# A change to a kernel

A Trainium2 kernel in raw Bass. Each change is traced through the code before it is run; then its result is given, and at the end why.

## The inputs

From the reference program:

~~~python
D_MODEL = 1024
BATCH = 1
SEQ = 128
DEPTH = 2
DEC_BATCH = 1
DEC_SEQ = 512
PAST_LEN = 128
GRID_W = 64
Q_BLOCK = 128
ROPE_BASE = 10000.0
NORM_EPS = 1e-6
HA = 4
DA = 64
HB = 4
NOPE = 64
ROPE_B = 32
VB = 128
Q_LORA = 192
KV_LORA = 128
HC = 8
NC = 64
W_LORA = 64
A_LORA = 64
G_LORA = 128
WKV_LN_EPS = 64e-5
WKV_DECAY_SCALE = 0.606531
HD = 8
PD = 64
G_SSM = 2
NS = 64
CHUNK = 128
D_INNER = HD * PD
CONV_CH = D_INNER + 2 * G_SSM * NS
F_FF = 2816
A_COLS = 3 * HA * 2 * DA
B_COLS = Q_LORA + KV_LORA + ROPE_B
C_COLS = 3 * HC * NC + 2 * W_LORA + 2 * A_LORA + G_LORA
D_COLS = D_INNER + CONV_CH + HD
MIX_WIDTH = HA * 2 * DA + HB * VB
kernel_name = 'hybrid_diffusion_trunk_step'
~~~

The reference program's inputs, by name, type and shape:

~~~text
x_prompt: float32 [1, 128, 1024]
x_sample: float32 [1, 512, 1024]
cache_l0_k: float32 [1, 4, 128, 128]
cache_l0_v: float32 [1, 4, 128, 128]
cache_l0_ckv: float32 [1, 128, 128]
cache_l0_kpe: float32 [1, 128, 32]
state_l1_wkv_fwd: float32 [1, 8, 64, 64]
state_l1_wkv_bwd: float32 [1, 8, 64, 64]
state_l1_ssm_fwd: float32 [1, 8, 64, 64]
state_l1_ssm_bwd: float32 [1, 8, 64, 64]
c: float32 [1, 1024]
c_ctx: float32 [1024]
ada_w_0: float32 [1024, 6144]
ada_b_0: float32 [6144]
norm1_0: float32 [1024]
norm2_0: float32 [1024]
ffn_up_0: float32 [1024, 5632]
ffn_conv_w_0: float32 [3, 5632]
ffn_conv_b_0: float32 [5632]
ffn_down_0: float32 [2816, 1024]
l0_w_in: float32 [1024, 1888]
l0_lambda_q1: float32 [64]
l0_lambda_k1: float32 [64]
l0_lambda_q2: float32 [64]
l0_lambda_k2: float32 [64]
l0_subln: float32 [128]
l0_q_norm: float32 [192]
l0_w_uq: float32 [192, 384]
l0_kv_norm: float32 [128]
l0_w_ukv: float32 [128, 768]
l0_w_out: float32 [1024, 1024]
ada_w_1: float32 [1024, 6144]
ada_b_1: float32 [6144]
norm1_1: float32 [1024]
norm2_1: float32 [1024]
ffn_up_1: float32 [1024, 5632]
ffn_conv_w_1: float32 [3, 5632]
ffn_conv_b_1: float32 [5632]
ffn_down_1: float32 [2816, 1024]
l1_w_in: float32 [1024, 3208]
l1_mu: float32 [1920]
l1_w0: float32 [2, 512]
l1_w2: float32 [2, 64, 512]
l1_a0: float32 [2, 512]
l1_a2: float32 [2, 64, 512]
l1_g2: float32 [128, 512]
l1_k_k: float32 [512]
l1_k_a: float32 [512]
l1_r_k: float32 [8, 64]
l1_ln_w: float32 [512]
l1_ln_b: float32 [512]
l1_conv_w: float32 [3, 768]
l1_conv_b: float32 [768]
l1_A_log: float32 [2, 8]
l1_dt_bias: float32 [2, 8]
l1_D: float32 [2, 8]
l1_gnorm: float32 [512]
l1_w_out: float32 [1024, 1024]
norm_f: float32 [1024]
~~~

## The kernel

This version passes the check below. Parts that the changes do not touch are left out, as marked.

~~~python
import math
from contextlib import ExitStack
import numpy as np
import concourse.bass as bass
from concourse import mybir
F32 = mybir.dt.float32
F32R = mybir.dt.float32r
ALU = mybir.AluOpType
ACT = mybir.ActivationFunctionType
AXX = mybir.AxisListType.X
P = 128
D = 1024
KT = D // P
NL, NP_, NPAST = 512, 128, 128
NT = NL + NP_
# ... lines 16 to 32 left out
def param_columns():
    at, n = {}, 0
    for name, w in ([("cond", 2 * KT)] +
# ... lines 36 to 43 left out
    return at, n
def const_columns():
    at, n = {}, 0
    for name, w in (("ident", P), ("blk", P), ("rotA", P), ("rotB", P), ("cosA", NL), ("sinA", NL),
                    ("cosB", NL), ("sinB", NL), ("gmask", 2 * P), ("wmask", 2 * P), ("wlev", 12 * 64),
                    ("id64", 64), ("reset65", 650), ("reset", NT), ("selh", 8 * P), ("selr", 4 * P)):
        at[name] = (n, w)
        n += w
    return at, n
def build(nc, t_in, t_out):
    PC, NPAR = param_columns()
    CC, NCON = const_columns()
    ctx = ExitStack()
    with ctx:
        def sb(name, n, dt=F32):
            return ctx.enter_context(nc.sbuf_tensor(name, [P, n], dt))
        def sem(name):
            return ctx.enter_context(nc.semaphore(name))
        ps_all = ctx.enter_context(nc.psum_tensor("ps", [P, 8 * 512], F32))
        def bank(b, n=512, p0=0, p1=P):
            return ps_all[p0:p1, 512 * b:512 * b + n]
        place = {}
        def placed(name, n):
            place[name] = -(-nc.sbuf_base // 32) * 32
            return sb(name, n)
        def rounded(name, over, at, n):
            return nc.alloc_sbuf_tensor_at(name, [P, n], F32R, offset=place[over] + 4 * at)
        ring = placed("ring", RING * SLOT)
        h_b = sb("h", KT * NT)
        merged_b = placed("merged", KT * NT)
        par = sb("par", NPAR)
        mods = sb("mods", 2 * 96)
        geff = sb("geff", 4 * 16)
        ones = sb("ones", P)
        ident = sb("ident", P)
        blk = sb("blk", P)
# ... lines 80 to 86 stand in the diff
            def take(n):
                a = work[:, pos[0]:pos[0] + n]
                pos[0] += n
                assert pos[0] <= WN, (pos[0], WN)
                return a
            return take
        take0 = area(0)
        hn_b = take0(KT * NT)
        W0 = KT * NT
        def tile(buf, t, a=0, b=NT, n=NT):
            return buf[:, t * n + a:t * n + b]
        h = lambda t, a=0, b=NT: tile(h_b, t, a, b)
        hn = lambda t, a=0, b=NT: tile(hn_b, t, a, b)
        merged = lambda t, a=0, b=NT: tile(merged_b, t, a, b)
        def pc(name, i=0, w=1, p0=0, p1=P):
            return par[p0:p1, PC[name] + i:PC[name] + i + w]
        blocks = []
        def kblock(src, c0, c1):
            return [(src[:, c0:c1].rearrange("(k p) c -> p k c", p=P), KT, 0, c1 - c0, c1 - c0)]
        IN_CUTS = [(c, c + 256) for c in range(1920, 2944, 256)] + [(2944, 3208)] + \
            [(c, min(c + 256, 1920)) for c in range(0, 1920, 256)]
        def plan():
            def ada(l, b):
                blocks.append(("ada", kblock(t_in[f"ada_w_{l}"], 512 * b, 512 * b + 512)))
            for l in range(2):
                if l == 0:
                    for b in range(ADA_FIRST):
                        ada(0, b)
                win = t_in[f"l{l}_w_in"]
                cuts = ((0, 512), (512, 1024), (1536, 1888), (1024, 1536)) if l == 0 else \
                    IN_CUTS
                for a, b in cuts:
                    blocks.append(("win", kblock(win, a, b)))
                if l == 0:
                    for n in range(ADA_FIRST, 24):
                        ada(n // 12, n % 12)
# ... lines 123 to 146 left out
        S = {}
        def sg(name):
            if name not in S:
                S[name] = sem(name)
            return S[name]
        phase = sem("phase_left")
        phase_no = [0, 0, 0, 0]
        def leave_phase(eng, who):
            phase_no[who] += 1
            eng.drain().then_inc(phase, 1)
            eng.wait_ge(phase, 4 * phase_no[who])
        PE_, ACT_, DVE_, POOL_ = range(4)
        class Chain:
            def __init__(self, eng, name):
                self.eng, self.sem, self.n = eng, sg(name), 0
            def __call__(self, ins):
                self.n += 1
                ins.then_inc(self.sem, 1)
                self.eng.wait_ge(self.sem, self.n)
        def mm(pe, out, lhsT, rhs, first=True, last=True):
            return pe.matmul(out, lhsT, rhs, start=first, stop=last)
        def project(pe, pair, lhs, rhs, nk, p1=P, toks=SEG, p0=0, before=None):
            for k in range(nk):
                if before is not None:
                    before(k)
                for a, b in toks:
                    ins = mm(pe, ps_all[p0:p1, 1024 * pair + a:1024 * pair + b], lhs(k), rhs(k, a, b),
                             k == 0, k == nk - 1)
            return ins
        def pair_ap(pair, a=0, b=NT, p0=0, p1=P):
            return ps_all[p0:p1, 1024 * pair + a:1024 * pair + b]
        def spair(pair, a=0, b=NT, p0=0, p1=P):
            o = 1024 * pair + 512 - NT // 2
            return ps_all[p0:p1, o + a:o + b]
        def project_split(pe, pair, wh, wl, xh, xl, nk, before=None, p1=P):
            for k in range(nk):
                if before is not None:
                    before(k)
                for w, x in ((wh, xh), (wh, xl), (wl, xh)):
                    for a, b in HALF:
                        ins = mm(pe, spair(pair, a, b, 0, p1), w(k), x(k, a, b), k == 0 and w is wh and x is xh,
                                 k == nk - 1 and w is wl)
# ... lines 189 to 195 stand in the diff
                ada_w[n] = next_block(pe)
# ... lines 197 to 204 stand in the diff
        def ada_turn(pe, n):
            pe.wait_ge(sg("ada_rowed"), n + 1)
# ... lines 207 to 217 stand in the diff
            dve.tensor_tensor(mods[:, 8 * n:8 * n + 8].rearrange("p (m c) -> p m c", c=2),
                              bank(ada_cols_bank(n), 8).rearrange("p (m c) -> p m c", c=2),
                              pc(f"ada_b{l}", 4 * b, 4).unsqueeze(2).to_broadcast([P, 4, 2]), ALU.add)\
                .then_inc(sg("ada_taken"), 1)
        def ada_gain(dve, l, i, ch):
            md = mods[:, 96 * l:96 * l + 96].rearrange("p (m c) -> p m c", c=2)
            g = geff[:, 16 * (2 * l + i):16 * (2 * l + i) + 16].rearrange("p (m c) -> p m c", c=2)
            ch(dve.tensor_scalar(g, md[:, 24 * i + 8:24 * i + 16, :], 1.0, None, ALU.add))
            ch(dve.tensor_tensor(g, g, pc(f"norm{i + 1}{l}", 0, KT).unsqueeze(2).to_broadcast([P, KT, 2]), ALU.mult))
        def mod(l, part, t, c):
            o = 96 * l + 2 * (8 * part + t) + c
            return mods[:, o:o + 1]
        def norm_square(act, n, t, base=None):
            if base is not None:
                act.wait_ge(sg("res_done"), base + t + 1)
            if t >= 2:
                act.wait_ge(sg("norm_sum"), 8 * n + t - 1)
            act.activation(tile(sqb, t % 2), h(t), ACT.Square).then_inc(sg("norm_sq"), 1)
        def norm_act(act, n, shift, nt=KT, split=False, meanwhile=None):
            act.wait_ge(sg("norm_sum"), 8 * n + 8)
            act.activation(stat[:, 0:NT], pair_ap(3), ACT.Sqrt, bias=small[:, 16:17], scale=1.0 / D)\
                .then_inc(sg("norm_root"), 1)
            if meanwhile is not None:
                meanwhile()
            if shift is not None:
                for t in range(nt):
                    act.wait_ge(sg("norm_scaled"), 8 * n + t + 1)
                    if split:
                        act.activation(xh(t, 0, NL), hn(t, 0, NL), ACT.Identity, bias=shift(t, 0))
                        act.activation(xh(t, NL, NT), hn(t, NL, NT), ACT.Identity, bias=shift(t, 1)).then_inc(sg("x_hi"), 1)
                        continue
                    act.activation(hn(t, 0, NL), hn(t, 0, NL), ACT.Identity, bias=shift(t, 0)).then_inc(sg("hn_half"), 1)
                    act.activation(hn(t, NL, NT), hn(t, NL, NT), ACT.Identity, bias=shift(t, 1)).then_inc(sg("hn_ready"), 1)
        def norm_sum(pe, n, t):
            pe.wait_ge(sg("norm_sq"), 8 * n + t + 1)
            for a, b in SEG:
                ins = mm(pe, pair_ap(3, a, b), ones[:, :], tile(sqb, t % 2, a, b), t == 0, t == KT - 1)
            ins.then_inc(sg("norm_sum"), 1)
        def norm_dve(dve, n, gain, ch, out=hn, shift=None, layer=0, meanwhile=None):
            dve.wait_ge(sg("norm_root"), n + 1)
            ch(dve.reciprocal(stat[:, NT:2 * NT], stat[:, 0:NT]))
            if meanwhile is not None:
                meanwhile()
            for t in range(KT):
                dve.scalar_tensor_tensor(out(t, 0, NL), h(t, 0, NL), gain(t, 0), stat[:, NT:NT + NL], ALU.mult, ALU.mult)
                dve.scalar_tensor_tensor(out(t, NL, NT), h(t, NL, NT), gain(t, 1), stat[:, NT + NL:2 * NT],
# ... lines 264 to 269 left out
        def norm_lo(dve, t, shift, layer):
            dve.wait_ge(sg("x_hi"), KT * layer + t + 1)
            for c, (a, b) in enumerate(SEG):
                ins = dve.scalar_tensor_tensor(xl(t, a, b), hn(t, a, b), shift(t, c), xh(t, a, b).bitcast(F32),
                                               ALU.add, ALU.subtract)
# ... lines 275 to 278 left out
        def residual_dve(dve, base, gate, ch, pair_ap=pair_ap, between=None):
            for m in range(KT):
# ... lines 281 to 283 left out
                dve.scalar_tensor_tensor(h(m, 0, NL), pair_ap(m % 2, 0, NL), gate(m, 0), h(m, 0, NL), ALU.mult, ALU.add)
                dve.scalar_tensor_tensor(h(m, NL, NT), pair_ap(m % 2, NL, NT), gate(m, 1), h(m, NL, NT),
                                         ALU.mult, ALU.add).then_inc(sg("res_done"), 1)
# ... lines 287 to 304 left out
        def conv3_dve(dve, acc, psrc, w0, w2, ch, final=None):
            for i, (a, b) in enumerate(SEG):
                ch(dve.scalar_tensor_tensor(acc(a + 1, b), psrc(a, b - 1), w0, acc(a + 1, b), ALU.mult, ALU.add))
            for i, (a, b) in enumerate(SEG):
                ins = dve.scalar_tensor_tensor(acc(a, b - 1), psrc(a + 1, b), w2, acc(a, b - 1), ALU.mult, ALU.add)
# ... lines 310 to 314 left out
        assert W0 + (FT + 4) * NT + 2 * SLOT <= WN
# ... lines 316 to 320 left out
        gh_conv, gh_stat = rounded("g_hi_conv", "work", W0 + FT * NT, 4 * NT), rounded("g_hi_stat", "stat", 0, 2 * NT)
# ... lines 322 to 385 left out
        def cw(l, tap, t):
            return pc(f"ffn_w{l}", tap * 2 * FT + t)
        def ffn_act(act, l):
            for m in range(FT):
                for half in range(2):
# ... lines 391 to 394 left out
                    act.activation(tile(cacc, 2 * (m % 2) + half), spair(n % 2), ACT.Identity,
                                   bias=pc(f"ffn_b{l}", half * FT + m), scale=cw(l, 1, half * FT + m))\
# ... lines 397 to 401 left out
                act.activation(a, a, ACT.Silu).then_inc(sg("gate_silu"), 1)
# ... lines 403 to 446 left out
        def stats_act(act, planned):
            i, c, items = planned
            for srcs, mat, scale, eps, outs in items:
# ... lines 450 to 457 left out
                act.activation(stat[:, (i % 2) * NT:(i % 2) * NT + NT], pair_ap(3), ACT.Sqrt,
                               bias=small[:, eps:eps + 1], scale=scale).then_inc(sg("st_root"), 1)
                i += 1
        def stats_pe(pe, planned):
            i, c, items = planned
            for srcs, mat, scale, eps, outs in items:
                if i >= 1:
                    pe.wait_ge(sg("st_root"), i)
                for j, (src, kk) in enumerate(srcs):
                    pe.wait_ge(sg("st_sq"), c + 1)
                    for a, b in SEG:
                        ins = mm(pe, pair_ap(3, a, b), mat[0:kk, :], sqb[0:kk, (c % 2) * NT + a:(c % 2) * NT + b],
# ... lines 470 to 473 left out
        def stats_dve(dve, planned, ch):
            i, c, items = planned
            for srcs, mat, scale, eps, outs in items:
                dve.wait_ge(sg("st_root"), i + 1)
                st = stat[:, (i % 2) * NT:(i % 2) * NT + NT]
                ch(dve.reciprocal(st, st))
# ... lines 480 to 489 left out
        pr_b, dT_b, dTp_b = tk(2 * 2 * NT), tk(2 * 5 * 512), tk(2 * P)
# ... lines 491 to 497 left out
        NEGLAM, SUB8 = 24, 25
        def rope(dve, x, x_raw, psum, cos, sin, ch, p0=0, p1=P, done=None):
            ch(dve.tensor_tensor(rt_b[p0:p1, :], psum, sin[p0:p1, :], ALU.mult))
            ch(dve.tensor_tensor(x, x, cos[p0:p1, :], ALU.mult))
            ins = dve.tensor_tensor(x, x, rt_b[p0:p1, :], ALU.add)
# ... lines 503 to 507 left out
        def mix0_pe(pe):
# ... lines 509 to 547 left out
            mm(pe, bank(6, 2), ones[0:64, :], small[0:64, 26:28]).then_inc(sg("lam_sum"), 1)
        low_norms = plan_stats([
            ([(tile(qd_b, 0), P), (qd_b[0:64, NT:2 * NT], 64)], ones, 1.0 / QL, 16,
             [(tile(qd_b, 0), tile(qd_b, 0), pc("q_norm", 0), P),
              (qd_b[0:64, NT:2 * NT], qd_b[0:64, NT:2 * NT], pc("q_norm", 1, 1, 0, 64), 64)]),
            ([(sqb[:, 0:NT] if False else merged(0), P)], ones, 1.0 / KVL, 16,
             [(merged(0), merged(0), pc("kv_norm"), P)])])
        def mix0_act(act):
            n = 0
            for m in range(8):
                act.wait_ge(sg("m0_prod"), n + 1)
                if m < 4:
                    act.activation(q(m), pair_ap(n % 3), ACT.Copy, scale=DA ** -0.5).then_inc(sg("m0_copied"), 1)
                else:
                    act.activation(kk_(m - 4, 0, NL), pair_ap(n % 3, 0, NL), ACT.Copy)
                    act.activation(kk_(m - 4, KP0, NK), pair_ap(n % 3, NL, NT), ACT.Copy).then_inc(sg("m0_copied"), 1)
                n += 1
            for i in range(4):
                act.wait_ge(sg("m0_prod"), n + 1)
                pp = n % 3
                if i == 0:
                    act.activation(tile(qd_b, 0), pair_ap(pp), ACT.Copy).then_inc(sg("m0_copied"), 1)
                elif i == 1:
                    act.activation(qd_b[0:64, NT:2 * NT], pair_ap(pp, 0, NT, 0, 64), ACT.Copy).then_inc(sg("m0_copied"), 1)
                elif i == 2:
                    act.activation(merged(0), pair_ap(pp), ACT.Copy).then_inc(sg("m0_copied"), 1)
                else:
                    act.activation(kpe_b[0:QK, 0:NL], pair_ap(pp, 0, NL, 0, QK), ACT.Copy)
                    act.activation(kpe_b[64:QK, KP0:NK], pair_ap(pp, NL, NT, 64, QK), ACT.Copy).then_inc(sg("m0_copied"), 1)
# ... lines 577 to 585 left out
            act.activation(small[:, 28:30], bank(6, 2), ACT.Exp).then_inc(sg("lam_exp"), 1)
        def mix0_dve(dve, ch):
# ... lines 588 to 601 left out
            dve.tensor_tensor(small[0:64, 26:28], lp[:, :, 0], lp[:, :, 1], ALU.mult).then_inc(sg("lam_prod"), 1)
            lam_init = 0.8 - 0.6 * math.exp(0.0)
            dve.wait_ge(sg("lam_exp"), 1)
            ch(dve.tensor_tensor(small[:, NEGLAM:NEGLAM + 1], small[:, 29:30], small[:, 28:29], ALU.subtract))
            ch(dve.tensor_scalar(small[:, NEGLAM:NEGLAM + 1], small[:, NEGLAM:NEGLAM + 1], -lam_init, None, ALU.add))
            ch(dve.tensor_scalar(small[:, SUB8:SUB8 + 1], pc("subln"), 1.0 - lam_init, None, ALU.mult))
        def att_units():
            return [(hd, qt) for hd in range(4) for qt in range(5)]
        def att_pe(pe, g):
            maps = 2 - g
            units = att_units()
            x = f"att{g}_"
            def scores(u):
                hd, qt = units[u]
                for s in range(maps):
                    i = maps * u + s
                    if i >= 2:
                        pe.wait_ge(sg(x + "exp"), i - 1)
# ... lines 620 to 622 left out
                    if qt < 4:
                        mm(pe, pair_ap(i % 2, 0, 512), lhs, key(0, 512))
                        ins = mm(pe, pair_ap(i % 2, 512, 640), lhs, key(512, 640))
                    else:
                        ins = mm(pe, pair_ap(i % 2, 0, P), lhs, key(KP0, NK))
                    ins.then_inc(sg(x + "scores"), 1)
            def transposes(u):
                hd, qt = units[u]
                pe.wait_ge(sg(x + "probs"), u + 1)
# ... lines 632 to 635 left out
                pb = pr_b[:, (u % 2) * 2 * NT:(u % 2) * 2 * NT + NT]
                for kt in range(5 if qt < 4 else 1):
                    ins = pe.transpose(bank(4)[:, P * kt:P * kt + P] if kt < 4 else bank(5, P), pb[:, P * kt:P * kt + P],
                                       ident[:, :])
# ... lines 640 to 650 left out
            for u in range(len(units) + 2):
                n = ADA_FIRST + 10 * g + u // 2
                if u % 2 == 0 and 2 <= u <= len(units):
                    ada_turn(pe, n - 1)
                if u < len(units):
                    scores(u)
                    ada_products(pe, n, range(4 * (u % 2), 4 * (u % 2) + 4))
                if 1 <= u <= len(units):
                    transposes(u - 1)
                if u >= 2 and units[u - 2][1] == 4:
                    values(units[u - 2][0])
        def att_act(act, g):
            maps = 2 - g
            units = att_units()
            x = f"att{g}_"
            for u in range(len(units) + 2):
                if u < len(units):
                    hd, qt = units[u]
                    w = NT if qt < 4 else P
                    for s in range(maps):
                        i = maps * u + s
                        act.wait_ge(sg(x + "max"), i + 1)
                        if u >= 2:
                            act.wait_ge(sg(x + "turned"), u - 1)
                        pb = pr_b[:, (u % 2) * 2 * NT + s * NT:(u % 2) * 2 * NT + s * NT + w]
                        c = 32 + (i % 4)
                        act.activation(pb, pair_ap(i % 2, 0, w), ACT.Exp, bias=small[:, c:c + 1],
                                       accum_out=small[:, c + 4:c + 5]).then_inc(sg(x + "exp"), 1)
                if 1 <= u <= len(units):
                    hd, qt = units[u - 1]
                    act.wait_ge(sg(x + "turned"), u)
                    if hd >= 2:
                        act.wait_ge(sg(x + "values"), hd - 1)
                    o = (hd % 2) * 2560
                    if qt < 4:
                        dst = dT_b[:, o:o + 2560].rearrange("p (k q) -> p k q", k=5)
                        act.activation(dst[:, 0:4, P * qt:P * qt + P], bank(4).rearrange("p (k q) -> p k q", k=4), ACT.Copy)
                        act.activation(dst[:, 4, P * qt:P * qt + P], bank(5, P), ACT.Copy).then_inc(sg(x + "turned_out"), 1)
                    else:
                        act.activation(dTp_b[:, (hd % 2) * P:(hd % 2) * P + P], bank(4, P), ACT.Copy)\
                            .then_inc(sg(x + "turned_out"), 1)
                if u >= 2 and units[u - 2][1] == 4:
                    hd = units[u - 2][0]
                    act.wait_ge(sg(x + "values"), hd + 1)
                    act.activation(merged(4 * g + hd, 0, NL), bank(6), ACT.Copy)
                    act.activation(merged(4 * g + hd, NL, NT), bank(5)[:, P:2 * P], ACT.Copy).then_inc(sg(x + "out"), 1)
        def att_dve(dve, g, ch):
# ... lines 698 to 731 stand in the diff
            for hd in range(4):
                if hd >= 2:
                    pe.wait_ge(sg("u0_copied"), hd - 1)
                for a, b in SEG:
                    mm(pe, pair_ap(hd % 2, a, b, 0, QK), wuq[:, QK * hd:QK * hd + QK], tile(qd_b, 0, a, b), True, False)
                    ins = mm(pe, pair_ap(hd % 2, a, b, 0, QK), wuq[0:64, 384 + QK * hd:384 + QK * hd + QK],
                             qd_b[0:64, NT + a:NT + b], False, True)
                ins.then_inc(sg("u0_prod"), 1)
            for hd in range(4):
                pe.wait_ge(sg("u0_copied"), hd + 3)
                for a, b in ((0, 512), (512, NK)):
                    ins = mm(pe, pair_ap(hd % 2, a, b, 0, 64), wukv[:, 192 * hd:192 * hd + 64], ckv_b[:, a:b])
                ins.then_inc(sg("u0_prod"), 1)
            for tt in range(6):
                pe.wait_ge(sg("u0_copied"), tt + 7)
                vcols = wukv[:, :].rearrange("p (h c) -> p h c", h=4)[:, :, 64:192]
                mm(pe, bank(2 * (tt % 2)), ckv_b[:, P * tt:P * tt + P], vcols).then_inc(sg("u0_prod"), 1)
            for hd in range(4):
                pe.wait_ge(sg("u0_copied"), 14)
                if hd >= 2:
                    pe.wait_ge(sg("u0_roped"), hd - 1)
                mm(pe, bank(4 + hd % 2, 512, 0, QK), rotB[0:QK, 0:QK], q_b[0:QK, NT * hd:NT * hd + NL]).then_inc(sg("u0_rot"), 1)
        def up0_act(act):
            for hd in range(4):
                act.wait_ge(sg("u0_prod"), hd + 1)
                act.activation(q_b[0:QK, NT * hd:NT * hd + NT], pair_ap(hd % 2, 0, NT, 0, QK), ACT.Copy,
                               scale=QK ** -0.5).then_inc(sg("u0_copied"), 1)
            for hd in range(4):
                act.wait_ge(sg("u0_prod"), hd + 5)
                act.activation(k_b[0:64, NK * hd:NK * hd + NK], pair_ap(hd % 2, 0, NK, 0, 64), ACT.Copy)\
                    .then_inc(sg("u0_copied"), 1)
            for tt in range(6):
                act.wait_ge(sg("u0_prod"), tt + 9)
                act.activation(v_b[:, 512 * tt:512 * tt + 512], bank(2 * (tt % 2)), ACT.Copy).then_inc(sg("u0_copied"), 1)
        def up0_pool(pool):
# ... lines 767 to 774 left out
        CB = WN - 15 * NT - 3 * 512
# ... lines 776 to 805 left out
        dt_raw, dt_sel = stat[0:8, 0:NT], stat[0:8, NT:NT + 104]
# ... lines 807 to 838 left out
        def p1_taps(n):
            _, _, i = p1_dst(n)
            if n < 10:
                return pc("conv_w", i), pc("conv_w", 6 + i), pc("conv_w", 12 + i), pc("conv_b", i)
            return (small[:, MUH + i:MUH + i + 1], small[:, MU1 + i:MU1 + i + 1], small[:, MUH + i:MUH + i + 1], 0.0)
# ... lines 844 to 850 left out
        def mix1_act(act):
            act.activation(small[0:40, EXPA:EXPA + 1], pc("A_log", 0, 1, 0, 40), ACT.Exp).then_inc(sg("exp_A"), 1)
            act.wait_ge(sg("mu_ready"), 1)
            for n in range(26):
# ... lines 855 to 864 left out
                if 13 <= n < 13 + len(SILU_N):
                    act.wait_ge(sg("p1_done"), 10)
                    buf, t, _ = p1_dst(SILU_N[n - 13])
                    act.activation(tile(buf, t), tile(buf, t), ACT.Silu).then_inc(sg("p1_silu"), 1)
# ... lines 869 to 871 left out
        spa, dA, cumA = sqb[:, 0:NT], sqb[:, NT:2 * NT], stat[:, 0:NT]
        def softplus_start_dve(dve):
            dve.scalar_tensor_tensor(spa[0:104, :], dq_b[0:104, :], -1.0, dq_b[0:104, :], ALU.mult, ALU.max).then_inc(sg("sp_abs"), 1)
        def decay_dve(dve, ch):
# ... lines 876 to 878 left out
            ch(dve.tensor_tensor(dq_b[0:104, :], dq_b[0:104, :], spa[0:104, :], ALU.add))
            dve.wait_ge(sg("exp_A"), 1)
            ch(dve.tensor_scalar(dA[0:40, :], dq_b[0:40, :], small[0:40, EXPA:EXPA + 1], -1.0, ALU.mult, ALU.mult))
            ch(dve.tensor_tensor_scan(cumA[0:40, :], c_reset[0:40, :], dA[0:40, :], 0.0, ALU.mult, ALU.add))
# ... lines 883 to 885 left out
            dve.tensor_tensor(c3(dq_b, 32, 40), c3(dq_b, 32, 40), c3(cumA, 32, 40)[:, :, P - 1:P].to_broadcast([8, 5, P]),
                              ALU.add).then_inc(sg("dq_ready"), 1)
        def mix1_dve(dve, ch):
            ch(dve.tensor_scalar(small[:, MUH:MUH + 15], pc("mu", 0, 15), 0.5, None, ALU.mult))
            ch(dve.tensor_scalar(small[:, KA1:KA1 + 4], pc("k_a", 0, 4), -1.0, 1.0, ALU.mult, ALU.add))
            ch(dve.tensor_tensor(small[:, DSUM:DSUM + 4], pc("Dskip", 0, 4), pc("Dskip", 4, 4), ALU.add))
            dve.tensor_scalar(small[:, MU1:MU1 + 15], pc("mu", 0, 15), -1.0, 1.0, ALU.mult, ALU.add).then_inc(sg("mu_ready"), 1)
            ch(dve.memset(dq_b[:, :], 0.0))
            ch(dve.memset(dt_sel, 0.0))
            for i in range(4):
                ch(dve.tensor_copy(dt_sel[:, 32 * i:32 * i + 8], ident[0:8, 0:8]))
            c = 0
            for n in range(26):
# ... lines 899 to 903 left out
                elif n == 10:
# ... lines 905 to 907 left out
                    for i in range(4):
                        ins = dve.tensor_scalar(dq_b[32 * i:32 * i + 8, :], spair(n % 3, 0, NT, 32 * i, 32 * i + 8),
                                                pc("dt_bias", 0, 1, 32 * i, 32 * i + 8), None, ALU.add)
# ... lines 911 to 937 left out
        def ssd_prep_dve(dve, ch):
            for t in range(4):
                ch(dve.tensor_scalar(merged(4 + t), tile(xs_b, t), small[:, DSUM + t:DSUM + t + 1], None, ALU.mult))
# ... lines 941 to 948 left out
        def ssd_prep_pe(pe):
            pe.wait_ge(sg("dq_ready"), 1)
            pe.wait_ge(sg("p1_silu"), 10)
            for c in range(5):
# ... lines 953 to 955 left out
                for t in range(4):
                    pe.transpose(bank(b0)[:, P * t:P * t + P], tile(xs_b, t, P * c, P * c + P), ident[:, :])
                pe.transpose(bank(b0 + 1)[:, 0:P], bc_b[:, P * c:P * c + P], ident[:, :])
                pe.transpose(bank(b0 + 1)[:, P:P + 104], dq_b[0:104, P * c:P * c + P], ident[0:104, 0:104])\
# ... lines 960 to 1013 left out
        def ssd_dve(dve, ch):
# ... lines 1015 to 1049 left out
            def back(u):
# ... lines 1051 to 1054 left out
                for g in range(2):
                    y3 = merged_b[:, (4 + 2 * g) * NT:(6 + 2 * g) * NT].rearrange("p (t n) -> p t n", n=NT)[:, :, P * c:P * c + P]
                    ch(dve.tensor_tensor(y3, y3, bank(5 + g, 256).rearrange("p (t n) -> p t n", n=P), ALU.add))
# ... lines 1058 to 1063 left out
                else:
                    dve.tensor_tensor(S3, S3, bank(7, 256).rearrange("p (r t) -> p r t", t=64), ALU.add)\
# ... lines 1066 to 1075 left out
        od_norm = plan_stats([([(merged(4 + t), P) for t in range(4)], ones, 1.0 / 512, 16,
                               [(merged(4 + t), merged(4 + t), pc("gnorm", t), P) for t in range(4)])])
# ... lines 1078 to 1089 left out
        en_b, agx_b, km_b = stat[:, 0:650], sqb[:, 0:NT], sqb[:, NT:2 * NT]
# ... lines 1091 to 1158 left out
        def wkv_pe(pe):
            for j in range(4):
# ... lines 1161 to 1163 left out
                for a, b in SEG:
                    ins = mm(pe, pair_ap(2 * (j % 2), a, b), blk[:, :], sqb[:, NT * (j % 2) + a:NT * (j % 2) + b])
                ins.then_inc(sg("wkv_ss"), 1)
            pe.wait_ge(sg("wkv_kk"), 4)
            for kind, n, i in wkv_order():
# ... lines 1169 to 1185 left out
                elif kind == "bktok":
                    banks = claim(pe, kind, n, i), claim(pe, kind, n, i, 1)
                    c0, c1 = HALF5[i]
                    for c in range(c0, c1):
                        for e in range(2):
                            p0, p1 = ROWS[e]
                            ins = pe.transpose(bank(banks[e])[:, 64 * (c - c0):64 * (c - c0) + 64], BK[p0:p1, c, e:e + 2, :],
                                               ident[p0:p1, p0:p1])
                    ins.then_inc(sg("wkv_bktok"), 1)
                elif kind == "vt":
                    to = claim(pe, kind, n, i)
                    for w in range(4 * i, min(4 * i + 4, 11)):
                        at = (8 + j) * NT + 64 * (w - 1)
                        ins = pe.transpose(bank(to)[:, P * (w - 4 * i):P * (w - 4 * i) + P], work[:, CB + at:CB + at + P], ident[:, :])
                    ins.then_inc(sg("wkv_vt"), 1)
                elif kind == "atok":
                    banks = claim(pe, kind, n, i), claim(pe, kind, n, i, 1)
                    c0, c1 = HALF5[i]
                    for c in range(c0, c1):
                        for e in range(2):
                            p0, p1 = ROWS[e]
                            at = 1344 * (n % 2) + 64 + P * c - 64 * e
                            ins = pe.transpose(bank(banks[e])[:, 64 * (c - c0):64 * (c - c0) + 64], AR_b[p0:p1, at:at + P],
                                               ident[p0:p1, p0:p1])
# ... lines 1210 to 1224 left out
                elif kind == "x0":
# ... lines 1226 to 1229 left out
                    for c in range(c0, c1):
                        for e in range(2):
                            p0, p1 = ROWS[e]
                            ins = mm(pe, bank(to)[p0:p1, 64 * (c - c0):64 * (c - c0) + 64], XT_(n)[p0:p1, c, :], ident[p0:p1, p0:p1])
# ... lines 1234 to 1322 left out
        def wkv_root_act(act, j):
# ... lines 1324 to 1326 left out
            act.activation(stat[:, NT * (j % 2):NT * (j % 2) + NT], pair_ap(2 * (j % 2)), ACT.Sqrt, bias=small[:, 17:18])\
# ... lines 1328 to 1390 left out
        def wkv_dve(dve, ch):
            for at, name in ((0, "w0"), (8, "a0")):
                ch(dve.tensor_scalar(hb_b[:, at:at + 8], pc(name, 0, 8), 0.5, None, ALU.mult))
            ch(dve.tensor_scalar(hb_b[:, 16:20], pc("k_a", 0, 4), 0.5, None, ALU.mult))
            ch(dve.tensor_scalar(hb_b[:, 20:24], pc("k_a", 0, 4), -0.5, 1.0, ALU.mult, ALU.add))
# ... lines 1396 to 1399 left out
            for j in range(4):
                dve.tensor_scalar(merged(j), k_(j), pc("k_k", j), None, ALU.mult).then_inc(sg("wkv_kx"), 1)
            for j in range(4):
                dve.wait_ge(sg("wkv_root"), j + 1)
                st = stat[:, NT * (j % 2):NT * (j % 2) + NT]
                ch(dve.reciprocal(st, st))
# ... lines 1406 to 1410 left out
            for kind, n, i in wkv_order():
# ... lines 1412 to 1415 left out
                if kind == "scan":
                    dve.wait_ge(sg("wkv_sw"), 2 * n + 2)
                    dve.tensor_tensor_scan(cum_b[:, :], c_reset2[:, :], swx_b[:, :], 0.0, ALU.mult, ALU.add)\
                        .then_inc(sg("wkv_scan"), 1)
                elif kind == "prod":
                    dve.wait_ge(sg("wkv_km"), n + 1)
                    ch(dve.scalar_tensor_tensor(agx_b[:, :], agx_b[:, :], 1.0, merged(j), ALU.add, ALU.mult))
# ... lines 1423 to 1446 left out
                elif kind == "xt":
                    lev, g = i
                    if lev < 5:
                        dve.wait_ge(sg("wkv_x"), 8 * n + 2 * (lev - 1) + g + 1)
                        x = X_(n)[:, 5 * g:5 * g + 5, :]
                        dve.tensor_tensor(x, x, VX(g), ALU.add).then_inc(sg("wkv_xu"), 1)
                    dve.wait_ge(sg("wkv_t"), 10 * n + 2 * (lev - 1) + g + 1)
                    x = XT_(n)[:, 5 * g:5 * g + 5, :]
                    dve.tensor_tensor(x, x, TT(g), ALU.add).then_inc(sg("wkv_tu"), 1)
                elif kind == "phi":
# ... lines 1457 to 1459 left out
                    dve.tensor_tensor(RP_[:, c0:c1, :], p[:, :, 0:64], AR(n)[:, c0:c1, 1, :], ALU.add)
                    done(dve.tensor_tensor(PH_[:, c0:c1, :], p[:, :, 64:128], many(c_id64[:, :], c1 - c0), ALU.add))
# ... lines 1462 to 1467 left out
                elif kind == "chain":
# ... lines 1469 to 1478 left out
                    else:
                        links += 1
                        dve.wait_ge(sg("wkv_link"), links)
                        dve.scalar_tensor_tensor(dst, bank(7, 64), pv(n, c), ZP_[:, c, :], ALU.mult, ALU.add)\
                            .then_inc(sg("wkv_s"), 1)
                elif kind == "y":
# ... lines 1485 to 1487 left out
                    done(dve.tensor_copy(to, bank(bank_of(kind, n, i), 320)) if d == 0 else
                         dve.tensor_tensor(to, to, bank(bank_of(kind, n, i), 320), ALU.add))
            dve.wait_ge(sg("wkv_s"), 10 * JOBS)
        def wkv_pool(pool):
            pl = Chain(pool, "pool_chain")
            pool.wait_ge(sg("wkv_loaded"), 16 * 5)
            for kind, n, i in wkv_order():
                j, d = n // 2, n % 2
                if kind == "lora":
                    pool.wait_ge(*evacuated("lora", n, i))
                    sw = sw65[:, 5 * i:5 * i + 5, 1:65]
                    pool.tensor_scalar(sw, sw, 1.0, None, ALU.add).then_inc(sg("wkv_sw"), 1)
                    pool.wait_ge(sg("wkv_sw"), 2 * n + i + 1)
                    if i == 1:
# ... lines 1502 to 1504 left out
                        pl(pool.tensor_scalar(km_b[:, :], agx_b[:, :], hb_b[:, 16 + j:17 + j], hb_b[:, 20 + j:21 + j], ALU.mult, ALU.add))
                        pool.tensor_tensor(km_b[:, :], km_b[:, :], k_(j), ALU.mult).then_inc(sg("wkv_km"), 1)
                        pool.wait_ge(sg("wkv_km"), n + 1)
                elif kind == "gram" and i == 2:
# ... lines 1509 to 1513 left out
                    pool.tensor_tensor(XT_(n), XT_(n), c_id64[:, :].unsqueeze(1).to_broadcast([P, NC, 64]), ALU.add)\
# ... lines 1515 to 1521 left out
        y_norms = [plan_stats([([(merged(j), P)], blk, 1.0 / 64, 18, [(merged(j), merged(j), pc("ln_w", j), P)])])
# ... lines 1523 to 1525 left out
        def post_pe(pe):
            for j in range(4):
                if j >= 3:
                    pe.wait_ge(sg("y_centred"), j - 2)
                for a, b in SEG:
                    ins = mm(pe, pair_ap(j % 3, a, b), blk[:, :], merged(j, a, b))
                ins.then_inc(sg("y_mean"), 1)
            pe.wait_ge(sg("y_centred"), 4)
            for j in range(4):
# ... lines 1535 to 1538 left out
                for a, b in SEG:
                    mm(pe, pair_ap(0, a, b), blk[:, :], bonus_b[j][:, a:b])
                    ins = mm(pe, pair_ap(1, a, b), g2s[:, P * j:P * j + P], low(2, a, b))
                ins.then_inc(sg("bonus"), 1)
                stats_pe(pe, y_norms[j])
        def post_act(act):
            act.wait_ge(sg("y_centred"), 4)
            for j in range(4):
                act.wait_ge(sg("bonus"), j + 1)
                act.activation(gates_b[j][:, :], pair_ap(1), ACT.Copy).then_inc(sg("gate_read"), 1)
                stats_act(act, y_norms[j])
        def post_dve(dve, ch):
            for j in range(4):
                dve.wait_ge(sg("y_mean"), j + 1)
                dve.scalar_tensor_tensor(merged(j), pair_ap(j % 3), -1.0 / 64, merged(j), ALU.mult, ALU.add)\
                    .then_inc(sg("y_centred"), 1)
            for j in range(4):
                dve.scalar_tensor_tensor(bonus_b[j][:, :], r_(j), pc("r_k", j), k_(j), ALU.mult, ALU.mult)\
                    .then_inc(sg("rk_ready"), 1)
            for j in range(4):
                dve.wait_ge(sg("bonus"), j + 1)
                dve.tensor_tensor(bonus_b[j][:, :], pair_ap(0), v_(j), ALU.mult).then_inc(sg("bonus_read"), 1)
                stats_dve(dve, y_norms[j], ch)
                dve.wait_ge(sg("bonus_read"), j + 1)
                ch(dve.scalar_tensor_tensor(merged(j), merged(j), pc("ln_b", j), bonus_b[j][:, :], ALU.add, ALU.add))
# ... lines 1564 to 1566 left out
        block = ctx.enter_context(nc.Block())
        @block.tensor
        def _(pe):
            pe.wait_ge(sg("cond_silu"), 1)
            ada_products(pe, 0, range(KT))
            for n in range(1, ADA_FIRST):
                ada_products(pe, n, range(KT))
                ada_turn(pe, n - 1)
            ada_turn(pe, ADA_FIRST - 1)
            for t in range(KT):
                norm_sum(pe, 0, t)
            mix0_pe(pe)
            leave_phase(pe, PE_)
            att_pe(pe, 0)
            stats_pe(pe, subln_norms)
            leave_phase(pe, PE_)
            up0_pe(pe)
            leave_phase(pe, PE_)
            att_pe(pe, 1)
            leave_phase(pe, PE_)
            wout_pe(pe, 0)
            ffn_pe(pe, 0)
            leave_phase(pe, PE_)
            mix1_pe(pe)
            leave_phase(pe, PE_)
            ssd_prep_pe(pe)
            ssd_pe(pe)
            pe.wait_ge(sg("od_gated"), 1)
            stats_pe(pe, od_norm)
            leave_phase(pe, PE_)
            wkv_pe(pe)
            leave_phase(pe, PE_)
            post_pe(pe)
            leave_phase(pe, PE_)
            wout_pe(pe, 16)
            ffn_pe(pe, 1)
# ... lines 1603 to 1610 stand in the diff
            norm_act(act, 0, lambda t, c: mod(0, 0, t, c))
            mix0_act(act)
            leave_phase(act, ACT_)
            att_act(act, 0)
            act.wait_ge(sg("att0_out"), 4)
            stats_act(act, subln_norms)
            leave_phase(act, ACT_)
            up0_act(act)
            leave_phase(act, ACT_)
            att_act(act, 1)
            leave_phase(act, ACT_)
            for t in range(KT):
                norm_square(act, 1, t, 0)
                if t == 3:
                    for part in range(WP):
                        w_hi_act(act, 0, 0, part, WP)
            norm_act(act, 1, lambda t, c: mod(0, 3, t, c), split=True)
            ffn_act(act, 0)
            leave_phase(act, ACT_)
            norm_act(act, 2, lambda t, c: mod(1, 0, t, c), split=True, meanwhile=lambda: in_hi(act, 0))
            mix1_act(act)
            leave_phase(act, ACT_)
            ssd_prep_act(act)
            ssd_act(act)
            act.wait_ge(sg("od_gated"), 1)
            stats_act(act, od_norm)
            leave_phase(act, ACT_)
            wkv_act(act)
            leave_phase(act, ACT_)
            post_act(act)
            leave_phase(act, ACT_)
            for t in range(KT):
                norm_square(act, 3, t, 16)
                if t == 3:
                    for part in range(WP):
                        w_hi_act(act, 1, 0, part, WP)
            norm_act(act, 3, lambda t, c: mod(1, 3, t, c), split=True)
            ffn_act(act, 1)
            norm_act(act, 4, None)
        @block.vector
        def _(dve):
# ... lines 1652 to 1660 stand in the diff
                ada_take_cols(dve, n - 1)
            ada_take_cols(dve, ADA_FIRST - 1)
            dve.wait_ge(sg("ada_taken"), ADA_FIRST)
            ada_gain(dve, 0, 0, ch)
            norm_dve(dve, 0, g_eff(0), ch)
            mix0_dve(dve, ch)
            leave_phase(dve, DVE_)
            att_dve(dve, 0, ch)
            stats_dve(dve, subln_norms, ch)
            leave_phase(dve, DVE_)
            up0_dve(dve, ch)
            leave_phase(dve, DVE_)
            att_dve(dve, 1, ch)
            dve.wait_ge(sg("ada_taken"), 24)
            for l, i in ((0, 1), (1, 0), (1, 1)):
                ada_gain(dve, l, i, ch)
            leave_phase(dve, DVE_)
            residual_dve(dve, 0, lambda t, c: mod(0, 2, t, c), ch,
                         between=lambda m: w_lo_dve(dve, 0, 0, m - 4, WP) if m >= 4 else None)
            norm_dve(dve, 1, g_eff(1), ch, shift=lambda t, c: mod(0, 3, t, c), layer=0)
            ffn_dve(dve, 0, ch)
            leave_phase(dve, DVE_)
            norm_dve(dve, 2, g_eff(2), ch, shift=lambda t, c: mod(1, 0, t, c), layer=1, meanwhile=lambda: in_lo(dve, 0))
            mix1_dve(dve, ch)
            leave_phase(dve, DVE_)
            ssd_prep_dve(dve, ch)
            ssd_dve(dve, ch)
            stats_dve(dve, od_norm, ch)
            leave_phase(dve, DVE_)
            wkv_dve(dve, ch)
            leave_phase(dve, DVE_)
            post_dve(dve, ch)
            leave_phase(dve, DVE_)
            residual_dve(dve, 16, lambda t, c: mod(1, 2, t, c), ch,
                         between=lambda m: w_lo_dve(dve, 1, 0, m - 4, WP) if m >= 4 else None)
            norm_dve(dve, 3, g_eff(3), ch, shift=lambda t, c: mod(1, 3, t, c), layer=2)
            ffn_dve(dve, 1, ch)
            norm_dve(dve, 4, lambda t, c: pc("norm_f", t), ch)
        outs = [0]
        @block.gpsimd
        def _(pool):
# ... lines 1702 to 1707 left out
            pool.dma_start(ident[:, :], cs("ident")).then_inc(sg("x_loaded"), 16)
# ... lines 1709 to 1720 left out
            pool.dma_start(rt_b[:, 0:P], cs("ident")).then_inc(sg("m0_loaded"), 16)
            pool.dma_start(rt_b[:, P:2 * P], cs("ident")).then_inc(sg("m0_loaded"), 16)
# ... lines 1723 to 1771 left out
def shape_constants():
# ... lines 1773 to 1779 left out
    put("ident", np.eye(P))
# ... lines 1781 to 1824 left out
def lay_out(inp):
# ... lines 1826 to 1830 left out
    put("cond", np.stack([pack_columns(f["c"][0]), pack_columns(f["c_ctx"])], 2).reshape(P, 16))
# ... lines 1832 to 1849 left out
    small = np.zeros((P, 2), np.float32)
    for base, d in ((0, 0), (32, 1), (64, 0), (96, 1)):
        small[base:base + 8, 0] = f["l1_dt_bias"][d]
    for base, d in ((0, 0), (32, 1)):
        small[base:base + 8, 1] = f["l1_A_log"][d]
    put("dt_bias", small)
# ... lines 1856 to 1889 left out
~~~

## The check

Each version is built for the chip and then run in the instruction-level simulator with its race detector on. The run must end, and the outputs must be finite and agree with the reference within bounds. A version can fail by a data race, a semaphore race, a deadlock, NaN or inf, wrong values, a read of memory that it has not written, or a refusal by the build. The simulator fills memory that was never written with NaN and refuses most reads of bytes that still belong to an earlier tile.

## Change 1, to the kernel above

~~~diff
--- before.py
+++ after.py
@@ -80,7 +80,8 @@
         stat = placed("stat", 2 * NT)
         sqb = sb("sqb", 2 * NT)
         small = sb("small", 160)
-        WN = 30800
+        cond_b = sb("cond", KT * 32)
+        WN = 30544
         work = placed("work", WN)
         def area(start):
             pos = [start]
@@ -189,7 +190,9 @@
             return ins
         ada_rows_bank = lambda n: 7 if n >= ADA_FIRST else 6 + n % 2
         ada_cols_bank = lambda n: 7 if n >= ADA_FIRST else 5
-        ada_row = lambda n: stat[0:2, 512 * (n % 2):512 * (n % 2) + 512]
+        ada_row = lambda n: stat[:, 512 * (n % 2):512 * (n % 2) + 512]
+        cond = cond_b[:, :].rearrange("p (k c) -> p k c", k=KT)
+        group_sum = small[:, 104:106]
         ada_w = {}
         def ada_products(pe, n, ks):
             if ks[0] == 0:
@@ -197,8 +200,8 @@
                 if n >= ADA_FIRST:
                     pe.wait_ge(sg("ada_taken"), n)
             for k in ks:
-                ins = mm(pe, bank(ada_rows_bank(n), 512, 0, 2), small[:, 2 * k:2 * k + 2], ada_w[n][:, k, :],
-                         k == 0, k == KT - 1)
+                p0 = 32 * (k % 4)
+                ins = mm(pe, bank(ada_rows_bank(n), 512, p0, p0 + 32), cond[:, k, :], ada_w[n][:, k, :], k < 4, k >= 4)
             if ks[-1] == KT - 1:
                 ins.then_inc(sg("ada_rows"), 1)
                 released.append((sg("ada_rows"), n + 1))
@@ -207,11 +210,11 @@
             if n >= 1:
                 pe.wait_ge(sg("ada_taken"), n)
             for m in range(4):
-                ins = mm(pe, bank(ada_cols_bank(n))[:, 2 * m:2 * m + 2], ada_row(n)[:, P * m:P * m + P], ident[0:2, 0:2])
+                ins = mm(pe, bank(ada_cols_bank(n))[:, 2 * m:2 * m + 2], ada_row(n)[:, P * m:P * m + P], group_sum)
             ins.then_inc(sg("ada_cols"), 1)
         def ada_take_rows(dve, n):
             dve.wait_ge(sg("ada_rows"), n + 1)
-            dve.tensor_copy(ada_row(n), bank(ada_rows_bank(n), 512, 0, 2)).then_inc(sg("ada_rowed"), 1)
+            dve.tensor_copy(ada_row(n), bank(ada_rows_bank(n))).then_inc(sg("ada_rowed"), 1)
         def ada_take_cols(dve, n):
             l, b = n // 12, n % 12
             dve.wait_ge(sg("ada_cols"), n + 1)
@@ -698,34 +701,38 @@
             maps = 2 - g
             units = att_units()
             x = f"att{g}_"
+            def largest(u, s):
+                i = maps * u + s
+                w = NT if units[u][1] < 4 else P
+                dve.wait_ge(sg(x + "scores"), i + 1)
+                c = 32 + (i % 4)
+                dve.tensor_reduce(small[:, c:c + 1], pair_ap(i % 2, 0, w), AXX, ALU.max, negate=True)\
+                    .then_inc(sg(x + "max"), 1)
+            def mix(v):
+                w = NT if units[v][1] < 4 else P
+                dve.wait_ge(sg(x + "exp"), maps * v + maps)
+                pb = pr_b[:, (v % 2) * 2 * NT:(v % 2) * 2 * NT + w]
+                c = 36 + (maps * v) % 4
+                ch(dve.reciprocal(small[:, c + 4:c + 4 + maps], small[:, c:c + maps]))
+                if g == 0:
+                    pb2 = pr_b[:, (v % 2) * 2 * NT + NT:(v % 2) * 2 * NT + NT + w]
+                    ch(dve.tensor_tensor(small[:, c + 5:c + 6], small[:, c + 5:c + 6], small[:, NEGLAM:NEGLAM + 1], ALU.mult))
+                    ch(dve.tensor_scalar(pb, pb, small[:, c + 4:c + 5], None, ALU.mult))
+                    dve.scalar_tensor_tensor(pb, pb2, small[:, c + 5:c + 6], pb, ALU.mult, ALU.add)\
+                        .then_inc(sg(x + "probs"), 1)
+                else:
+                    dve.tensor_scalar(pb, pb, small[:, c + 4:c + 5], None, ALU.mult).then_inc(sg(x + "probs"), 1)
             for u in range(len(units) + 1):
                 n = ADA_FIRST + 10 * g + u // 2
+                if u >= 1:
+                    mix(u - 1)
                 if u % 2 == 0 and u >= 2:
                     ada_take_rows(dve, n - 1)
+                if u < len(units):
+                    for s in range(maps):
+                        largest(u, s)
+                if u % 2 == 0 and u >= 2:
                     ada_take_cols(dve, n - 1)
-                if u < len(units):
-                    w = NT if units[u][1] < 4 else P
-                    for s in range(maps):
-                        i = maps * u + s
-                        dve.wait_ge(sg(x + "scores"), i + 1)
-                        c = 32 + (i % 4)
-                        dve.tensor_reduce(small[:, c:c + 1], pair_ap(i % 2, 0, w), AXX, ALU.max, negate=True)\
-                            .then_inc(sg(x + "max"), 1)
-                if u >= 1:
-                    v = u - 1
-                    w = NT if units[v][1] < 4 else P
-                    dve.wait_ge(sg(x + "exp"), maps * v + maps)
-                    pb = pr_b[:, (v % 2) * 2 * NT:(v % 2) * 2 * NT + w]
-                    c = 36 + (maps * v) % 4
-                    ch(dve.reciprocal(small[:, c + 4:c + 4 + maps], small[:, c:c + maps]))
-                    if g == 0:
-                        pb2 = pr_b[:, (v % 2) * 2 * NT + NT:(v % 2) * 2 * NT + NT + w]
-                        ch(dve.tensor_tensor(small[:, c + 5:c + 6], small[:, c + 5:c + 6], small[:, NEGLAM:NEGLAM + 1], ALU.mult))
-                        ch(dve.tensor_scalar(pb, pb, small[:, c + 4:c + 5], None, ALU.mult))
-                        dve.scalar_tensor_tensor(pb, pb2, small[:, c + 5:c + 6], pb, ALU.mult, ALU.add)\
-                            .then_inc(sg(x + "probs"), 1)
-                    else:
-                        dve.tensor_scalar(pb, pb, small[:, c + 4:c + 5], None, ALU.mult).then_inc(sg(x + "probs"), 1)
         subln_norms = plan_stats([
             ([(merged(t), P)], ones, 1.0 / P, 16, [(merged(t), merged(t), small[:, SUB8:SUB8 + 1], P)]) for t in range(4)])
         def up0_pe(pe):
@@ -1603,8 +1610,9 @@
         @block.scalar
         def _(act):
             act.wait_ge(sg("par_loaded"), 16)
-            act.activation(small[:, 0:16], pc("cond", 0, 16), ACT.Silu).then_inc(sg("cond_silu"), 1)
             act.wait_ge(sg("eps_ready"), 1)
+            act.activation(cond[:, :, 0:2], pc("cond", 0, 16).rearrange("p (k c) -> p k c", c=2), ACT.Silu)\
+                .then_inc(sg("cond_silu"), 1)
             act.wait_ge(sg("x_loaded"), 16 * 4)
             for t in range(KT):
                 norm_square(act, 0, t)
@@ -1652,9 +1660,13 @@
             ch = Chain(dve, "vector_chain")
             for col, val in ((16, EPS), (17, 1e-12), (18, 64e-5), (19, 1.0)):
                 ch(dve.memset(small[:, col:col + 1], val))
+            ch(dve.memset(cond_b[:, :], 0.0))
             dve.memset(ones[:, :], 1.0).then_inc(sg("eps_ready"), 1)
             dve.wait_ge(sg("par_loaded"), 16)
             dve.wait_ge(sg("x_loaded"), 16 * 4)
+            ch(dve.tensor_tensor(group_sum, ident[:, 0:2], ident[:, 32:34], ALU.add))
+            for g in (64, 96):
+                ch(dve.tensor_tensor(group_sum, group_sum, ident[:, g:g + 2], ALU.add))
             ada_take_rows(dve, 0)
             for n in range(1, ADA_FIRST):
                 ada_take_rows(dve, n)
~~~

### Trace

1. Hunks in order.
 - `WN` goes from 30800 to 30544, and `cond_b = sb("cond", KT * 32)` adds 256 fp32 columns before `work`.
 - `ada_row` widens from partitions 0:2 of `stat` to all 128. New names are `cond` ([P, 8, 32]) and `group_sum` (`small[:, 104:106]`).
 - `ada_products` writes four 32-partition strips of its bank, with new start and stop flags.
 - `ada_turn` contracts over 128 partitions with `group_sum`, and `ada_take_rows` copies the whole bank.
 - `att_dve` becomes mix(u-1), rows, largest(u), cols. It was rows, cols, largest(u), mix(u-1).
 - ACT waits `eps_ready` before its Silu, which now writes `cond`.
 - DVE memsets `cond_b` and builds `group_sum`.

2. Space. The new buffer takes 256 columns and `work` gives up 256, so the total is unchanged. Inside `work`, the printed assert is `W0 + (FT + 4) * NT + 2 * SLOT <= WN`. With W0 = 5120 and 26 * 640 = 16640, SLOT may be at most 4392. The widest printed block is 512 columns by KT = 8, or 4096, and 29952 fits. SLOT itself and the other `take` calls are in lines left out. `CB` moves down by 256 to 19408, and what lies below it is also left out.

3. `cond` layout. `lay_out` stacks two packed column sets on axis 2 and reshapes to 16, so column 2k+c holds tile k of condition c. The Silu input `rearrange("p (k c) -> p k c", c=2)` is [P, 8, 2], and the output `cond[:, :, 0:2]` has the same shape with step 32. The other 30 columns of each tile come from `ch(dve.memset(cond_b[:, :], 0.0))`. Could that memset land after the Silu? `Chain` waits for its completion before the `ones` memset that increments `eps_ready`. ACT waits `eps_ready` before writing, and PE waits `cond_silu` before reading. That is one ordered line of three engines. DVE's memsets need nothing from ACT, so the earlier wait adds no cycle.

4. The product matmuls. k=0 writes bank partitions 0:32, k=1 32:64, k=2 64:96 and k=3 96:128, each with start. k=4..7 revisit the same strips without start and with stop. Does k=1's start erase k=0's bits? The Trainium skill's PSUM page gives the zero region as the bank times only the quadrants written, and calls groups in different quadrants independent. Each start therefore clears its own strip, and k+4 adds to k. The operands are lhsT [128, 32] and rhs [128, 512], giving an output of [32, 512], one bank. The TensorE page allows output starts at 0/32/64/96 as column tiles. All four strips use the full 128 rows, so they are not the different row tiles that collide in a bank. Base 96 is the least familiar operand, but the page allows it.

5. Arithmetic of the turn. Row 32g+c of the bank holds the sum of k=g and k=g+4 for condition c, and the other rows are zero. `group_sum` adds `ident[:, 0:2]`, `[:, 32:34]`, `[:, 64:66]` and `[:, 96:98]`, so its column c is one at partitions c, 32+c, 64+c and 96+c. `ada_row(n)[:, P*m:P*m+P]` as lhsT [128, 128] against [128, 2] gives [128, 2], the full sum over eight tiles. The value agrees with the old path apart from addition order.

6. First writes. The DVE copy reads 128 x 512 of PSUM, and the four strips cover every row and column, so nothing unwritten is read. `group_sum` is built after `x_loaded` reaches 64. The `ident` load increments that semaphore; the other loads on it are partly left out. Each add is chained, and `ada_rowed` is later on the same engine, so PE's turn wait covers it. Do columns 104:106 have another writer? Printed attention columns reach 43. `MUH`, `DSUM` and `EXPA` have left-out values, but their printed writes are in layer 1, after n=23 is taken.

7. Wider `stat`. Which uses of partitions 2..127 overlap? `norm_act` writes `stat[:, 0:NT]` after `norm_sum`. PE issues those sums after `ada_turn(ADA_FIRST-1)`, and matmuls complete in program order. `stats_act` for `subln_norms` likewise follows PE's last turn of g=0, since `stats_pe` comes after `att_pe`. Every one of these printed uses already covered partitions 0:2 too. For slot reuse, row n overwrites row n-2, and `ada_take_cols(n-2)` has waited for `ada_cols` n-1 by then. The wider footprint meets the same order.

8. Bank reuse. Before attention, rows alternate between banks 6 and 7. Products(n+1) follow turn(n-1), which waits for `ada_rowed` n; that is the copy of row block n-1, in the very bank n+1 uses. In attention, rows and columns share bank 7. The turn waits for the rows copy, and the next products wait `ada_taken` n. Between the two halves of one n only banks 0-6 are written by the printed calls, so the open accumulation is not cleared.

9. Reordered DVE loop, g=0, maps 2. At u=0: largest(0) gives max 1,2 and ACT gives exp 1,2. At u=1: mix(0) waits exp 2 and raises probs 1; then largest(1) waits scores 4. PE at u=1 issues scores(1) first, needing exp 1 and 2, then the second half of the products, then transposes(0), which needs probs 1. At u=2 PE sits in `ada_turn(n-1)` until `ada_rowed`. DVE is at mix(1), waiting exp 4. Is exp 4 free of that turn? It needs max 4 from largest(1), whose scores(1) were issued at PE u=1; ACT at u=1 has no `turned` wait before its exps. So mix(1) and take_rows finish, and PE passes to scores(2). DVE largest(2) runs, then take_cols, which meets `ada_cols`. PE's products(n), waiting `ada_taken`, are after scores(2), so no cycle forms.

10. Middle and last trips. At u=10, mix(9) waits exp 20, which needs scores(9) from PE u=9 and `turned` 8 from transposes(7) at PE u=8; both precede turn at u=10. At u=20, mix(19) waits exp 40, then rows, no largest, then cols. PE's turn follows the rows and transposes(19) follows probs 20. g=1 with maps 1 has the same order: mix(u-1) waits exp u.

11. Small columns after the reorder. Max i goes to 32+i%4, last read by exp i-4, which an earlier mix has awaited. Mix(v) reads 36+(2v)%4 and writes four above. Unit v+1's sums go to the other pair, and for g=1 to the next column. The probability slot u%2 is guarded by `turned` u-1 on ACT. No new overlap arises.

12. Weighing. No printed line yields a fault. The riskiest new access is the whole-bank copy of four quadrants, closed by the strips at `p0 = 32 * (k % 4)` with `k < 4` as start and by the in-order `ada_rows` increment. What remains is unseen: builder acceptance of base 96, the smaller `WN` against left-out layouts, and columns 104:106. The forecast is a pass, with build refusal as the likeliest alternative.

Verdict before the run: it passes the check (chance of passing: 80 in 100).

### Result

The version failed with a data race.

~~~text
PsumBankConflict: PSUM bank conflict (core 0): PE WRITE(ps) and the earlier DVE READ(ps) both use PSUM bank 7, partitions 0-31, and nothing orders them: the earlier instruction is DVE instruction #214 and engine PE is only synchronized with DVE instructions through #213.
Prior Instruction I-17242 : DVE TensorTensor wait:S[ada_cols]>=14 out=[dt.float32@mods_set+104:[[192, 128], [1, 8]]] in=[dt.float32@ps_set+3584:[[4096, 128], [1, 8]], dt.float32@par_set+260:[[601, 128], [1, 4], [0, 2]]] op=AluOpType.add  update:S[ada_taken]++1
Current Instruction I-879 :  PE Matmult out=[dt.float32@ps_set+3584:[[4096, 128], [1, 128]]] in=[dt.float32@sqb_set+1152:[[1280, 128], [1, 128]], dt.float32@ones_set:[[128, 128], [1, 128]]] start_tensor_calc=True stop_tensor_calc=True tile_size=(128, 128) tile_position=(0, 0)  update:S[st_sum]++1
~~~

## Trying a fix

PE's matmul of `stats_pe(pe, subln_norms)` writes bank 7 (3584 = 7 * 512) from `sqb`, slot 1, and raises `st_sum`. DVE #214 reads bank 7 in `ada_take_cols(13)`: it waits `ada_cols` 14, writes `mods` column 104 = 8 * 13, and raises `ada_taken` to 14. Both happen around the last trip of g=0, where n-1 = ADA_FIRST + 9. Formerly DVE took these columns before `mix(19)`, so `probs` 20, awaited by `transposes(19)`, covered the read. `mix(u - 1)`, now at the head of the trip, puts it behind `mix(19)`, and no later products of g=0 wait `ada_taken`. PE needs that wait before `stats_pe`; the new order can stay. The end of g=1 is ordered by `leave_phase`, and `up0_pe` uses banks 0 to 5.

~~~diff
--- before.py
+++ after.py
@@ -1586,4 +1586,5 @@
             leave_phase(pe, PE_)
             att_pe(pe, 0)
+            pe.wait_ge(sg("ada_taken"), ADA_FIRST + 10)
             stats_pe(pe, subln_norms)
             leave_phase(pe, PE_)
~~~

PE now waits for `ada_taken` 14, raised by the very read named, before the statistics write `pair_ap(3)`; ACT's later read of that pair follows `st_sum`. No cycle arises: DVE's last columns need only `ada_cols` 14, which PE raises at u=20, before the wait. The remaining risk is a later fault the stop hid, likely in left-out layouts of the smaller `work`. A pass is expected. Chance of passing: 88 in 100.

The patched version passed the check.

The pass confirms the cause; the patched version was not run on a chip. The wait cures the fault. It holds every matmul of these statistics, those in bank 6 of `pair_ap(3)` too, though only bank 7 needs it. PE gives up starting the statistics beside the last column read. The end of `att_pe` could hold it too. "need only `ada_cols` 14" is false: those columns also follow `mix(19)`, so `exp` 40, raised earlier. That ACT's read follows `st_sum` rests on left-out lines.

## Why change 1 failed

By the Trainium skill's PSUM page, two engines that access one bank and quadrant must be ordered, whatever their columns; an actual overlap is a hardware error with wrong data. A chip is exposed too, though whether the two would ever meet there was not run.

The trace in hindsight. Step 8 stopped too early. Its line "the next products wait `ada_taken` n" holds inside the loop, but after n = 13 no products of g = 0 follow: the next user of bank 7 is `stats_pe(pe, subln_norms)`, straight after `att_pe(pe, 0)`.

Step 7 named `stats_pe` but asked only about `stat`. Its conclusion there holds: PE issues `values(3)` after its last turn, and `act.wait_ge(sg("att0_out"), 4)` puts ACT behind that.

Step 10 wrote out the last trip, with cols after probs 20, and tested it for a cycle alone. Asking which semaphore tells PE that cols 13 had finished would have shown none before the matmul that the message names; the patched version supplies one. Step 12's "No printed line yields a fault" is therefore false: both accesses of the conflict come from printed lines.

To carry over. When instructions on one engine are reordered around a semaphore increment, list the accesses that moved behind it and find what still orders each with the next access that conflicts with it. In PSUM that includes any other engine's access to the same bank and quadrant. Include the access after the loop's last trip.
